# A change to a kernel

A Trainium2 kernel in Tile. Each change is traced through the code before it is run; then its result is given, and at the end why.

## The inputs

From the reference program:

~~~python
D_MODEL = 1024
BATCH = 1
SEQ = 512
DEPTH = 1
GRID_W = 64
HEAD_DIM = 64
NA_HEADS = 8
NA_KH_MAX = 8
NA_KW = 16
NA_QBLK = 16
NA_BAND = 2 * NA_KW
NA_W = NA_HEADS * HEAD_DIM
GQA_HEADS = 8
GQA_KV_HEADS = 2
GQA_QBLK = 128
ROPE_THETA = 10000.0
GQA_Q_W = GQA_HEADS * HEAD_DIM
GQA_KV_W = GQA_KV_HEADS * HEAD_DIM
MEM_TOKENS = 256
MEM_HEADS = 4
MEM_HEAD_DIM = 128
MEM_W = MEM_HEADS * MEM_HEAD_DIM
N_BRANCH = 3
BRANCH_WIDTH = 512
GATE_W = N_BRANCH * D_MODEL
IN_W = 3 * NA_W + GQA_Q_W + 2 * GQA_KV_W + MEM_W + GATE_W
N_EXPERTS = 16
EC_CAPACITY_FACTOR = 2
D_FF_EXPERT = 1024
LN_EPS = 1e-5
RMS_EPS = 1e-6
DN_ALPHA = (2 * DEPTH) ** 0.25
DN_BETA = (8 * DEPTH) ** -0.25
NEG_INF = -1e30
kernel_name = "hybrid_natten_gqa_mem_ec_moe_deepnorm"
_drawn_inputs = setup_inputs
def setup_inputs(seed: int = 0) -> dict:
    key = jax.random.key(seed)
    ks = jax.random.split(key, 20)
    def nrm(k, shape, scale):
        return jax.random.normal(k, shape, jnp.float32) * scale
    return {
        "x": nrm(ks[0], (BATCH, SEQ, D_MODEL), 1.0),
        "mem": nrm(ks[1], (BATCH, MEM_TOKENS, D_MODEL), 1.0),
        "w_in": nrm(ks[2], (DEPTH, D_MODEL, IN_W), D_MODEL ** -0.5),
        "b_gate": nrm(ks[3], (DEPTH, GATE_W), 0.1),
        "na_rpb": nrm(ks[4], (DEPTH, NA_HEADS, 2 * NA_KH_MAX - 1, 2 * NA_KW - 1), 0.05),
        "gqa_q_gain": 1.0 + nrm(ks[5], (DEPTH, HEAD_DIM), 0.1),
        "gqa_k_gain": 1.0 + nrm(ks[6], (DEPTH, HEAD_DIM), 0.1),
        "w_mem_kv": nrm(ks[7], (DEPTH, D_MODEL, 2 * MEM_W), D_MODEL ** -0.5),
        "w_branch": nrm(ks[8], (DEPTH, N_BRANCH, BRANCH_WIDTH, D_MODEL), BRANCH_WIDTH ** -0.5),
        "w_out": nrm(ks[9], (DEPTH, D_MODEL, D_MODEL), D_MODEL ** -0.5 * DN_BETA),
        "ln1_g": 1.0 + nrm(ks[10], (DEPTH, D_MODEL), 0.1),
        "ln1_b": nrm(ks[11], (DEPTH, D_MODEL), 0.02),
        "w_router": nrm(ks[12], (DEPTH, D_MODEL, N_EXPERTS), D_MODEL ** -0.5),
        "w_gate_up": nrm(ks[13], (DEPTH, N_EXPERTS, D_MODEL, 2 * D_FF_EXPERT), D_MODEL ** -0.5),
        "w_down": nrm(ks[14], (DEPTH, N_EXPERTS, D_FF_EXPERT, D_MODEL), D_FF_EXPERT ** -0.5 * DN_BETA),
        "ln2_g": 1.0 + nrm(ks[15], (DEPTH, D_MODEL), 0.1),
        "ln2_b": nrm(ks[16], (DEPTH, D_MODEL), 0.02),
    }
def setup_inputs(seed=0):
    import zlib
    import numpy as np
    out = dict(_drawn_inputs(seed))
    spreads = {}
    factors = {'b_gate': 8.0,
     'na_rpb': 26.693,
     'gqa_q_gain': 8.0,
     'gqa_k_gain': 8.0,
     'ln1_b': 2.799,
     'ln2_b': 2.869}
    for name, (base, spread) in spreads.items():
        noise = np.random.default_rng([zlib.crc32(name.encode()), seed]).standard_normal(out[name].shape)
        drawn = base * np.exp(spread * noise) if base else spread * noise
        out[name] = __import__('jax').numpy.asarray(drawn.astype(out[name].dtype))
    for name, factor in factors.items():
        out[name] = (out[name] * factor).astype(out[name].dtype)
    return out
~~~

## The kernel

This version passes the check below. Parts that the changes do not touch are left out, as marked.

~~~python
import math
from contextlib import ExitStack
import concourse.bass as bass
import concourse.tile as tile
from concourse import mybir
from concourse.masks import make_identity
from concourse._compat import with_exitstack
F32 = mybir.dt.float32
F32R = mybir.dt.float32r
F16 = mybir.dt.float16
I32 = mybir.dt.int32
AF = mybir.ActivationFunctionType
ALU = mybir.AluOpType
AX = mybir.AxisListType
PSUM = bass.MemoryType.PSUM
P = 128
D = 1024
S = 512
KD = 8
NT = 4
NEXP = 16
CAP = 64
DN_ALPHA = 2.0 ** 0.25
LN_EPS = 1e-5
RMS_EPS = 1e-6
# ... lines 26 to 32 stand in the diff
LAST_ROWS = "bf"
# ... lines 34 to 40 stand in the diff
N_SINGLE = 51
N_PAIR = N_SINGLE + len(RING) - len(ONCE)
# ... lines 43 to 49 stand in the diff
    order = []
    for e in range(NEXP):
        lead = {NEXP - 2: 3, NEXP - 1: 1}.get(e, 4)
        order += [("gu", e, k) for k in range(lead)]
        if e:
            order += [("dn", e - 1, k) for k in range(4)]
        order += [("gu", e, k) for k in range(lead, KD)]
    return order + [("dn", NEXP - 1, k) for k in range(4)]
def expert_loads():
    order = expert_order()
    leave = {t: order.index(("gu", e, 0)) for t, e in LEAVE.items()}
    free, loads, tag, i = list(RING), [], [], 0
    for n in range(len(order)):
        while free and i < len(order):
            most = [w for a, w in WIDTHS if i >= a][-1]
            group = [g for g in (QUADS if i >= N_PAIR else PAIRS) if free[0] in g]
# ... lines 66 to 73 left out
            loads.append((i, tags))
# ... lines 75 to 78 left out
        if t not in ONCE and not (t in LEAVE and n >= leave[t]):
            free.append(t)
# ... lines 81 to 83 left out
def layer_kernel(ctx: ExitStack, tc: tile.TileContext, xt, xn, first0, wu, bgate, rpb, gains, wrt,
# ... lines 85 to 94 left out
    mp = mixers.enter_context(tc.tile_pool(name="mp", bufs=1, reuse_waits="tile"))
    ps = ctx.enter_context(tc.tile_pool(name="ps", bufs=1, space=PSUM))
    ctx.enter_context(tc.manual_schedule())
    def R(tag, shape, name, dt=F32, bufs=None):
        return (rp if tag in STAY else mp).tile(shape, dt, name=name, tag=tag, bufs=bufs)
    for t in PLACES:
        for q in PAIRED.get(t, (t,)):
            R(q, [P, 1024 if t in PAIRED else 2048], f"place{q}")
# ... lines 103 to 114 left out
    def RH(tag, name, dt=F32R):
        return Halves(*(R(tag + c, [P, 4, S], name + c, dt) for c in "ab"))
    turn = {"S": 0, "T": 0}
# ... lines 118 to 126 left out
    def hi_lo(hi, lo, src):
        nc.scalar.copy(hi, src)
        nc.vector.tensor_tensor(lo, src, hi.bitcast(F32), op=ALU.subtract)
# ... lines 130 to 141 left out
            twins[tag] = [R(tag, [P, 2, 1024], f"{tag}_twin", dt), 0]
        t = twins[tag]
        t[1] += 1
        return t[0][:, (t[1] - 1) % 2]
    def hi_tile(i):
        return R(("hi", "hiB", "hi3")[i % 3], [P, 1024], f"whi{i}", F32R)
    class Stream:
        AHEAD_DMA = 2
        def __init__(self):
            self.nd = 0
            self.ns = 0
# ... lines 153 to 166 stand in the diff
            else:
                t = twin("raw")
            nc.sync.dma_start(t, wu[i])
            self.raw[i] = t
            self.nd += 1
            for f in after.pop(i, ()):
                f()
        def _split(self):
            i = self.ns
            if i >= self.nd:
                self._dma()
            raw = self.raw.pop(i)
            if i in HOMES:
                both = R(HOMES[i], [P, 2, 1024], f"whl{i}", F32R)
                hi, lo = both[:, 0], both[:, 1]
            else:
                hi = hi_tile(i)
                lo = lo_tile(i)
            hi_lo(hi, lo, raw)
            self.hl[i] = (hi, lo)
            self.ns += 1
        def prefetch(self, n=2):
            while self.ns < min(self.stop, self.used + n):
# ... lines 190 to 196 stand in the diff
                self._split()
            r = [self.hl.pop(self.used + j) for j in range(n)]
            self.used += n
            return r
    def lo_tile(i):
        if i % 3 == 2:
            return R("lo2", [P, 1024], f"wlo{i}", F32R)
        return twin("lo", F32R)
    after = {}
    ws = Stream()
    fr = [R(t, [P, 2, 768], f"first{j}") for j, t in enumerate(("A2", "Ma"))]
    fh = [R(t, [P, 2, 768], f"firsth{j}", F32R) for j, t in enumerate(("A3", "E0"))]
    fl = [R(t, [P, 2, 768], f"firstl{j}", F32R) for j, t in enumerate(("A4", "Mb"))]
# ... lines 210 to 218 left out
    xh = RH("G0", "xh")
    xl = RH("G1", "xl")
    xr = [R("A0", [P, 4, S], "xr0"), R("A1", [P, 4, S], "xr1")]
    def load_x(c):
        nc.sync.dma_start(xr[c // 2][:, 2 * (c % 2):2 * (c % 2) + 2], xt[:, 2 * c:2 * c + 2])
    for i in range(4):
        nc.sync.dma_start(fr[i // 2][:, i % 2], first0[:, i])
    ws.nd = 1
    for _ in range(5):
        ws._dma()
    for c in range(4):
        load_x(c)
        ws._dma()
    for i in range(4):
        hi_lo(fh[i // 2][:, i % 2], fl[i // 2][:, i % 2], fr[i // 2][:, i % 2])
    ws.hl[0] = None
    ws.ns = 1
    def split_x(c):
        hi_lo(xh[:, 2 * c:2 * c + 2], xl[:, 2 * c:2 * c + 2], xr[c // 2][:, 2 * (c % 2):2 * (c % 2) + 2])
# ... lines 238 to 251 left out
    bg_t = consts[:, 480:504]
    nc.sync.dma_start(bg_t, bgate)
    nc.gpsimd.tensor_scalar(bg_t, bg_t, 0.5, None, op0=ALU.mult)
# ... lines 255 to 268 left out
    def t_unit(acc, u, rh, rl):
        h = u[0].rearrange("p (k c) -> p k c", k=KD)
        lo = u[1].rearrange("p (k c) -> p k c", k=KD)
        t_piece(acc, lambda k: h[:, k], lambda k: lo[:, k], rh, rl, KD)
    def n_chunk(acc, us, ah, al, m, hooks={}):
        c = slice(m * P, (m + 1) * P)
        for k in range(KD):
            hooks.get(k, lambda: None)()
            h = us[k // 4][0].rearrange("p (k c) -> p k c", k=4)[:, k % 4]
            lo = us[k // 4][1].rearrange("p (k c) -> p k c", k=4)[:, k % 4]
            nc.tensor.matmul(acc, ah[:, k, c], h, start=(k == 0), stop=False)
            nc.tensor.matmul(acc, ah[:, k, c], lo, start=False, stop=False)
# ... lines 281 to 292 left out
    ST = {}
    def g_mem():
        ST["A5"] = R("A5", [P, 2, 1024], "mkzs")
        ST["A6"] = R("A6", [P, 2, 1024], "mvzs")
        mk = R("bf", [P, 2, 4, 256], "mkT", F32R)
        mv = ST["A6"][:, 0].rearrange("p (m f) -> p m f", m=2)
        qm = [R(t, [P, 4, S], f"qmT{t}", F32R) for t in ("A2", "Ma")]
        ST.update(mkT=mk, mv=mv, qmT=qm)
        def k_item(h):
            u, = ws.take()
            ws.prefetch()
# ... lines 304 to 310 left out
            yield
            hi_lo(mk[:, 0, h], mk[:, 1, h], acc[:, :256])
        def q_item(h):
            u, = ws.take()
            ws.prefetch()
            acc = PB("mm", f"qm{h}")
            t_unit(acc, u, xh, xl)
            yield
            nc.scalar.activation(qm[0][:, h], acc, AF.Copy, scale=1.0 / math.sqrt(128.0))
            nc.vector.scalar_tensor_tensor(qm[1][:, h], acc, 1.0 / math.sqrt(128.0), qm[0][:, h].bitcast(F32),
                                           op0=ALU.mult, op1=ALU.subtract)
        def v_item(q):
            us = ws.take(2)
            for m in range(2):
                acc = PB("mm", f"mv{q}{m}")
                n_chunk(acc[:, :256], us, memh, meml, m)
                ws.prefetch(1 + m)
                if q == 0:
                    split_x(2 + m)
                yield
                nc.scalar.copy(mv[:, m, q * 256:(q + 1) * 256], acc[:, :256])
        for h in range(4):
            yield from k_item(h)
        for q in range(2):
            yield from v_item(q)
        for h in range(4):
            yield from q_item(h)
# ... lines 338 to 340 left out
    def rope_stages(q, zs, nh, which):
# ... lines 342 to 351 left out
        def s2():
            nc.vector.tensor_reduce(ss, sq, axis=AX.X, op=ALU.add)
# ... lines 354 to 358 left out
        def s4(part):
            z2 = zs.rearrange("p m (h i two) -> p m h i two", i=32, two=2)
            u2 = sqf[:, :n * 64].rearrange("p (m h i two) -> p m h i two", m=NT, i=32, two=2)
            t2 = t.rearrange("p (m h i two) -> p m h i two", m=NT, i=32, two=2)
# ... lines 363 to 365 left out
            if part == 0:
                for i in range(2):
                    nc.vector.tensor_tensor(t2[:, :, :, :, i], z2[:, :, :, :, i], cb, op=ALU.mult)
                    nc.vector.tensor_tensor(u2[:, :, :, :, i], z2[:, :, :, :, 1 - i], sb, op=ALU.mult)
            else:
                for i, op in enumerate((ALU.subtract, ALU.add)):
                    nc.vector.tensor_tensor(d2[:, :, :, :, i], t2[:, :, :, :, i], u2[:, :, :, :, i], op=op)
# ... lines 373 to 380 left out
        def sk(g):
            if not kT:
                kT.append(heads_T(0))
# ... lines 384 to 386 left out
            for o in (0, 64):
                nc.vector.tensor_tensor(klo[o:o + 64, g], src, khh[o:o + 64, g].bitcast(F32), op=ALU.subtract)
        def sq_(pair):
            hp = 2 * (q - 1) + pair
            tp = heads_T(pair)
            for h in range(2):
                src = tp[h * 64:h * 64 + 64]
                d = ST["qs"][hp // 2][:, 2 * (hp % 2) + h]
                hb = 64 * (hp // 2)
                lb = 64 - hb
                nc.scalar.copy(d[hb:hb + 64], src)
                nc.vector.tensor_tensor(d[lb:lb + 64], src, d[hb:hb + 64].bitcast(F32), op=ALU.subtract)
# ... lines 399 to 402 left out
    def g_gqa():
        kk = R("A7", [P, 4, S], "kk", F32R)
        b1t = R("B1", [P, 2, 1024], "vgt")
        vg = b1t[:, 0, :512].rearrange("p (m f) -> p m f", m=NT)
        ST.update(khh=kk[:, 0:2], klo=kk[:, 2:4], vg=vg, qs=(R("A4", [P, 4, S], "qs0", F32R), R("A8", [P, 4, S], "qs1", F32R)),
                  rope=(R("VS", [P, 1024], "ropesq"), b1t[:, 1]), zr=R("B0", [P, 2, 1024], "ropeout"))
        for q in range(3):
            us = ws.take(2)
            zs = ST["A5" if q % 2 else "A6"][:, 1, :512 if q == 0 else 1024].rearrange("p (m c) -> p m c", m=NT)
            for m in range(NT):
                acc = PB("mm", f"gq{q}{m}")
                n_chunk(acc[:, :256], us, xh, xl, m)
                ws.prefetch(2 if m == NT - 1 else 1)
                yield
# ... lines 417 to 422 left out
    def g_na_v():
        v = R("B0", [P, NT, S], "v_na")
        ST["v_na"] = v
        us = ws.take(4)
        for m in range(NT):
            acc = PB("mm", f"nv{m}")
            c = slice(m * P, (m + 1) * P)
            for k in range(KD):
                h, lo = (x.rearrange("p (k c) -> p k c", k=2)[:, k % 2] for x in us[k // 2])
                nc.tensor.matmul(acc, xh[:, k, c], h, start=(k == 0), stop=False)
                nc.tensor.matmul(acc, xh[:, k, c], lo, start=False, stop=False)
                nc.tensor.matmul(acc, xl[:, k, c], h, start=False, stop=(k == KD - 1))
                if k % 4 == 3:
                    if k == 3 and m:
                        ws.prefetch(min(m, 2))
                    yield
            nc.scalar.copy(v[:, m], acc)
        vs = R("VS", [P, 3, S], "v_shift")
        ST["v_shift"] = vs
        nc.sync.dma_start(vs[0:64], v[64:128, 0:3])
        nc.sync.dma_start(vs[64:128], v[0:64, 1:4])
# ... lines 444 to 453 stand in the diff
        t4 = spare.rearrange("p (k c) -> p k c", k=4)
        def split(i, tag, t):
            both = R(tag, [P, 2, 4, 256], f"mx{i}", F32R)
            mixed[f"t{i}"] = both[:, 0], both[:, 1]
            nc.scalar.copy(both[:, 0], t)
            nc.gpsimd.tensor_tensor(both[:, 1], t, both[:, 0].bitcast(F32), op=ALU.subtract)
# ... lines 460 to 466 stand in the diff
        mixed["raw4"] = t4
    def mix_last():
        mixed["t4"] = quarter(xh.t[0], 1), quarter(xl.t[0], 1)
        hi_lo(*mixed["t4"], mixed.pop("raw4"))
        mixed["x11"] = quarter(xh.t[0], 0), quarter(xl.t[0], 0)
        for c in range(2):
            mixed[f"x2{c + 1}"] = quarter(xh.t[1], c), quarter(xl.t[1], c)
    class Couple:
        def __init__(self, p):
            self.p = p
            ws.ahead()
# ... lines 478 to 487 stand in the diff
                lo = R("lo2", [P, 1024], f"wlo{self.p}{n}", F32R) if i == 2 else twins["lo"][0][:, i]
                hl = R(("hi", "hiB", "hi3")[i], [P, 1024], f"whi{self.p}{n}", F32R), lo
            hi_lo(*hl, src.rearrange("p h c -> p (h c)"))
            self.cells[n] = hl
        def sums_pool(self):
            a, b, t = self.a, self.b, self.sums
            nc.gpsimd.tensor_tensor(t[:, 0], b[:, 0], b[:, 1], op=ALU.add)
            nc.gpsimd.tensor_tensor(b[:, 0], a[:, 0], b[:, 0], op=ALU.subtract)
        def first(self):
            self.cell("a", self.a)
            nc.vector.tensor_tensor(self.sums[:, 1], self.sums[:, 0], self.a[:, 0], op=ALU.subtract)
        def second(self):
            self.cell("c", self.sums)
        def third(self):
            self.cell("b", self.b)
        def last_sum(self):
            nc.vector.tensor_tensor(self.a[:, 1], self.a[:, 1], self.sums[:, 1], op=ALU.subtract)
        def fourth(self):
            self.cells["d"] = tuple(ST["rest"][:, self.p % 2, i] for i in range(2))
            hi_lo(*self.cells["d"], self.a[:, 1])
    def block(acc, cell, half, x, first=False, last=False):
        wh, wl = (w[:, half * 512:half * 512 + 512].rearrange("p (k c) -> p k c", k=4) for w in cell)
        th, tl = mixed[x]
        for k in range(4):
            nc.tensor.matmul(acc, wh[:, k], th[:, k], start=first and k == 0, stop=False)
            nc.tensor.matmul(acc, wh[:, k], tl[:, k], start=False, stop=False)
            nc.tensor.matmul(acc, wl[:, k], th[:, k], start=False, stop=last and k == 3)
    def g_couple(name, c, nxt, evx, evy):
        cells = c.cells
        x, y = (PB("mm", f"{name}{i}") for i in "xy")
        x0, x1, y0, y1 = x[:, :256], x[:, 256:], y[:, :256], y[:, 256:]
        xs, ys = ST["kept"][:, :512], ST["kept"][:, 512:1024]
        nxt(0)
        block(x0, cells["a"], 0, "x11", first=True)
        block(x1, cells["c"], 0, "t1", last=True)
        nc.scalar.copy(xs, x)
        nxt(1)
        block(y0, cells["c"], 1, "t2", first=True)
        block(y1, cells["b"], 1, "t4", last=True)
        nc.scalar.copy(ys, y)
        for i, j in ((ys[:, :256], xs[:, :256]), (xs[:, 256:], ys[:, :256]), (ys[:, 256:], ys[:, :256])):
            nc.gpsimd.tensor_tensor(i, i, j, op=ALU.add)
        nxt(2)
        yield
        block(x0, cells["a"], 1, "x21", first=True)
        block(x1, cells["d"], 0, "x22", last=True)
        nc.vector.tensor_tensor(x, x, xs, op=ALU.add)
        nxt(3)
        block(y0, cells["b"], 0, "t3", first=True, last=True)
        yield
        evx(x)
        nc.vector.tensor_tensor(y1, y0, xs[:, 256:], op=ALU.add)
        nc.vector.tensor_tensor(y0, y0, ys[:, 256:], op=ALU.add)
        evy(y)
    def gate_out(g, j, dst):
        return lambda acc: nc.scalar.activation(dst(), acc, AF.Tanh, bias=bg_t[:, g * 8 + j:g * 8 + j + 1], scale=0.5)
    def gate_piece(g, j, dst):
        u, = ws.take()
# ... lines 546 to 552 stand in the diff
        lo = u[1].rearrange("p (k c) -> p k c", k=4)[:, :, jj * P:(jj + 1) * P]
        t_piece(acc, lambda k: h[:, k], lambda k: lo[:, k], yh, yl, 4)
        return acc
    def g_branch(g, first, pre=None):
        if first:
            ST["macc"] = RH("M", "macc", F32)
        macc = ST["macc"]
        for jp in range(4):
            th = []
# ... lines 562 to 577 stand in the diff
                yield
                if first:
                    nc.vector.scalar_tensor_tensor(macc[:, j], th[jj], 1.0, acc, op0=ALU.add, op1=ALU.mult)
                else:
                    tmp = R("tmp", [P, S], f"tm{g}{j}", bufs=2)
                    nc.vector.scalar_tensor_tensor(tmp, th[jj], 1.0, acc, op0=ALU.add, op1=ALU.mult)
                    nc.gpsimd.tensor_tensor(macc[:, j], macc[:, j], tmp, op=ALU.add)
            if pre:
                yield from pre(jp)
    def g_na_qk(hp):
        if hp == 0:
            ST["nqk"] = R("A0", [P, 4, S], "nqk", F32R)
            ST["nklo"] = R("A1", [P, 2, S], "nklo", F32R)
        st, klo = ST["nqk"], ST["nklo"]
        for i in range(2):
            u, = ws.take()
            ws.prefetch()
            acc = PB("mm", f"nqk{hp}{i}")
            t_unit(acc, u, xh, xl)
            yield
            for h in range(2):
                hb = 64 * h
                lb = 64 - hb
                src = acc[hb:hb + 64]
                if i == 0:
                    q = st[:, h]
                    nc.scalar.activation(q[hb:hb + 64], src, AF.Copy, scale=0.125)
                    nc.vector.scalar_tensor_tensor(q[lb:lb + 64], src, 0.125, q[hb:hb + 64].bitcast(F32),
                                                   op0=ALU.mult, op1=ALU.subtract)
                else:
                    k = st[:, 2 + h]
                    nc.scalar.copy(k[hb:hb + 64], src)
                    nc.scalar.copy(k[lb:lb + 64], src)
                    for o in (hb, lb):
                        nc.vector.tensor_tensor(klo[o:o + 64, h], src, k[o:o + 64].bitcast(F32), op=ALU.subtract)
    def g_na_gates():
        sg = ST["sg"] = []
# ... lines 615 to 637 stand in the diff
        nc.vector.reciprocal(rc, sm)
        for h in range(2):
            nc.vector.tensor_scalar(heads(h), heads(h), rc[:, h:h + 1], None, op0=ALU.mult)
    class MemUnit:
        GROUP = 1
        def __init__(self, hp, m):
            self.hp, self.m = hp, m
        def S(self):
            self.s = PB("S", f"ms{self.hp}{self.m}", (P, 2, 256))
            for h in range(2):
                hh = 2 * self.hp + h
# ... lines 649 to 653 left out
        def soft(self):
# ... lines 655 to 657 left out
            nc.vector.tensor_reduce(nm, self.s, axis=AX.X, op=ALU.max, negate=True)
            for h in range(2):
                nc.scalar.activation(self.p[:, h], self.s[:, h], AF.Exp, bias=nm[:, h:h + 1],
# ... lines 661 to 663 left out
        def T(self):
            self.t = PB("T", f"mt{self.hp}{self.m}", (P, 4, P))
            for i in range(4):
                nc.tensor.transpose(self.t[:, i], self.p[:, i // 2, (i % 2) * P:(i % 2 + 1) * P], ident)
        def tev(self):
            self.pt = twin("PT")[:, :512].rearrange("p (k c) -> p k c", k=4)
            nc.vector.tensor_copy(self.pt, self.t)
        def PV(self, _):
            self.y = PB("Y", f"my{self.hp}{self.m}", (P, 2, P))
            for h in range(2):
                hh = 2 * self.hp + h
# ... lines 675 to 677 left out
        def yev(self, _):
            yh, yl = ST["y2"]
            d = (slice(None), slice(2 * self.hp, 2 * self.hp + 2), slice(self.m * P, (self.m + 1) * P))
            hi_lo(yh[d], yl[d], self.y)
    class GqaUnit:
        GROUP = 2
        def __init__(self, hp, m):
            self.hp, self.m = hp, m
        def S(self):
            self.s = []
            for h in range(2):
                g = self.hp // 2
                tok = slice(self.m * P, (self.m + 1) * P)
                q = ST["qs"][g][:, 2 * (self.hp % 2) + h, tok]
                s = PB("S", f"gs{self.hp}{self.m}{h}")
                nc.tensor.matmul(s, q, ST["khh"][:, g], start=True, stop=False)
                nc.tensor.matmul(s, q, ST["klo"][:, g], start=False, stop=True)
                self.s.append(s)
        def soft(self):
# ... lines 697 to 699 left out
            for h in range(2):
                nc.vector.tensor_reduce(nm[:, h:h + 1], self.s[h], axis=AX.X, op=ALU.max, negate=True)
                nc.scalar.activation(self.p[:, h], self.s[h], AF.Exp, bias=nm[:, h:h + 1],
# ... lines 703 to 705 left out
        def T(self):
            self.t = []
            for h in range(2):
                t = PB("T", f"gt{self.hp}{self.m}{h}", (P, 4, P))
                for kc in range(4):
                    nc.tensor.transpose(t[:, kc], self.p[:, h, kc * P:(kc + 1) * P], ident)
                self.t.append(t)
        def tev(self):
            self.pt = twin("PT").rearrange("p (h k c) -> p h k c", h=2, k=4)
            nc.vector.tensor_copy(self.pt[:, 0], self.t[0])
            nc.scalar.copy(self.pt[:, 1], self.t[1])
        def PV(self, group):
            self.y = PB("Y", f"gy{self.hp}{self.m}")
            kvh = self.hp // 2
            for j, u in enumerate(group):
                for kc in range(4):
                    for h in range(2):
                        nc.tensor.matmul(self.y[h * 64:h * 64 + 64, j * P:(j + 1) * P],
                                         ST["vg"][:, kc, kvh * 64:kvh * 64 + 64], u.pt[:, h, kc],
                                         start=(kc == 0), stop=(kc == 3))
        def yev(self, group):
            yh, yl = ST["y1"]
            n = len(group) * P
            d = (slice(None), self.hp, slice(self.m * P, self.m * P + n))
            hi_lo(yh[d], yl[d], self.y[:, :n])
    def na_bias(hp):
        bf = bias[:, :768].rearrange("p (h r c) -> p h r c", h=2, r=8)
        for bq in range(2):
            for c in range(8):
                p0 = bq * 64 + c
                nc.sync.dma_start(bf[p0:p0 + 57:8], bass.AP(
                    tensor=rpb.tensor, offset=rpb.offset + 2 * hp * 8 * 63 + 15 - 8 * bq - c,
                    ap=[[64 * 63, 8], [63, 16], [1, 48]]))
        bm = R("A8" if hp % 2 == 0 else "B1", [P, 2, 3, 256], f"bm{hp}")
        for ty in range(3):
            for h in range(2):
                nc.gpsimd.tensor_tensor(
                    bm[:, h, ty].rearrange("p (b r c) -> p r b c", b=4, r=8),
                    bf[:, h, :, 16 - 8 * ty:48 - 8 * ty].rearrange("p r (b c) -> p r b c", b=4),
                    mask_t[:, ty, None, :].to_broadcast([P, 8, 32]).rearrange("p r (b c) -> p r b c", b=4),
                    op=ALU.add)
        ST[f"bm{hp}"] = bm
    class NaUnit:
        BLK = (0, 1, 3, 4)
        GROUP = 2
        def __init__(self, hp, cp2):
            self.hp, self.cp2 = hp, cp2
            self.id = f"{hp}{cp2}"
        def S(self):
            self.s = [PB("S", f"ns{self.id}{h}", (P, 2, 256)) for h in range(2)]
# ... lines 756 to 763 left out
        def soft(self):
# ... lines 765 to 767 left out
            bm = ST[f"bm{self.hp}"]
            for h in range(2):
                nc.vector.tensor_tensor(self.p[:, h], self.s[h], bm[:, h, self.cp2:self.cp2 + 2], op=ALU.add)
                nc.vector.tensor_reduce(nm[:, h], self.p[:, h], axis=AX.X, op=ALU.max, negate=True)
                for i in range(2):
                    nc.scalar.activation(self.p[:, h, i], self.p[:, h, i], AF.Exp, bias=nm[:, h, i:i + 1],
# ... lines 774 to 786 left out
        def tev(self):
            self.pt = twin("PT").rearrange("p (h k c) -> p h k c", h=2, k=4)
# ... lines 789 to 794 left out
        def products(self, y):
            for i in range(2):
                cb = 2 * self.cp2 + i
                for kc in range(2):
# ... lines 799 to 802 left out
                    for h in range(2):
                        hh = 2 * self.hp + h
                        nc.tensor.matmul(y[h * 64:h * 64 + 64, i], vt[:, hh * 64:hh * 64 + 64],
                                         self.pt[:, h, 2 * i + kc], start=(kc == 0), stop=(kc == 1))
        def yev(self, group):
            yh, yl = ST["y0"]
            n = 2 * len(group)
            d = (slice(None), self.hp, slice(2 * self.cp2 * P, (2 * self.cp2 + n) * P))
            hi_lo(yh[d].rearrange("p (i c) -> p i c", i=n), yl[d].rearrange("p (i c) -> p i c", i=n), self.y[:, :n])
    class Attn:
# ... lines 813 to 818 left out
        def step(self):
# ... lines 820 to 825 left out
            if u:
                u.S()
# ... lines 828 to 846 left out
        def drain(self):
            while self.step():
                pass
    at = Attn()
    def run(gen, every=0.0, delay=0):
        acc = -every * delay
        for _ in gen:
            acc += every
            while acc >= 1.0:
                acc -= 1.0
                at.step()
            if bg:
                bg.pop(0)()
    class Ring:
        def __init__(self):
            self.order = expert_order()
            self.loads = expert_loads()
            self.free = set(RING)
# ... lines 865 to 870 left out
            self.limit = N_SINGLE
        def group(self, groups, limit):
            self.limit = limit
            self.pairs = {t: (f"W{PAIRS.index(g[:2])}", 2048 * len(g), 2048 * j) for g in groups for j, t in enumerate(g)}
            self.upto(len(self.order))
        def place(self, tags, name):
            if self.pairs and tags[0] in self.pairs:
                tag, size, at = self.pairs[tags[0]]
                if at == 0:
                    self.wide = R(tag, [P, size], name)
                return self.wide[:, at:at + 2048 * len(tags)]
            return R(tags[0], [P, 2048], name)
        def load(self):
# ... lines 884 to 891 left out
            else:
                full = self.place(tags, name)
# ... lines 894 to 904 left out
        def upto(self, n):
            while self.loads and self.n < n and self.free.issuperset(self.loads[0][1]) and self.n < self.limit:
                self.load()
        def more(self, limit):
            self.upto(min(limit, self.n + 1))
# ... lines 910 to 917 left out
    for i in range(3):
        after[N_UNITS - 12 + i] = [lambda: ring.more(3)]
    after[N_UNITS - 8] = [lambda: ring.more(10)] * 4
    after[N_UNITS - 7] = [lambda: ring.more(10)] * 3
    run(g_mem())
    ST["y2"] = (R("A0", [P, 4, S], "ymh", F32R), R("A1", [P, 4, S], "yml", F32R))
    at.add([MemUnit(hp, m) for hp in range(2) for m in range(NT)])
    run(g_gqa(), 0.85)
    at.drain()
    dump("ymh", ST["y2"][0].bitcast(F32))
    ST["y1"] = (R("A2", [P, 4, S], "ygh", F32R), R("A3", [P, 4, S], "ygl", F32R))
    at.add([GqaUnit(hp, m) for hp in range(4) for m in range(NT)])
    run(g_branch(2, True), 1.0, 4)
    run(g_na_v(), 1.0)
# ... lines 932 to 940 stand in the diff
    ST["y0"] = (R("A5", [P, 4, S], "ynh", F32R), R("A6", [P, 4, S], "ynl", F32R))
    def between(jp):
        while at.units:
            at.step()
        if jp < 3:
            na_bias(jp + 1)
            yield from g_na_qk(jp + 1)
            at.add([NaUnit(jp + 1, i) for i in range(2)])
    run(g_branch(1, False, between), 0.5)
    rt = R("bf", [P, 32, 64], "rt")
# ... lines 951 to 978 left out
    def router_scale():
        nc.vector.tensor_reduce(fold, ident.rearrange("p (j e) -> p e j", e=32)[:, :NEXP], axis=AX.X, op=ALU.add)
        for i, w in enumerate((wg_t, wb_t)):
            nc.vector.tensor_tensor(w, wr_t, lnT[:, i, :, None].to_broadcast([P, KD, NEXP]), op=ALU.mult)
            nc.vector.tensor_reduce(wsum[:, i], w.rearrange("p k e -> p e k"), axis=AX.X, op=ALU.add)
    def router_sums():
        wps.append(PB("S", "wps")[:, :2 * NEXP])
# ... lines 986 to 991 left out
    run(g_na_gates(), 1.0)
# ... lines 993 to 995 left out
    mhl = [R(t, [P, 2, KD, P], f"mhl{m}", F32R) for m, t in enumerate(("G0a", "G0b", "G1a", "G1b"))]
    macc = ST["macc"]
    def g_na_proj():
        for jp in range(4):
            u, = ws.take()
            ws.prefetch()
            for jj in range(2):
                j = 2 * jp + jj
                acc = proj_piece(u, jj, *ST["y0"], f"pr0{j}")
                yield
                tmp = R("tmp", [P, S], f"tm0{j}", bufs=2)
                nc.vector.scalar_tensor_tensor(tmp, ST["sg"][j // 4][:, j % 4], 1.0, acc, op0=ALU.add, op1=ALU.mult)
                nc.vector.tensor_tensor(tmp, tmp, macc[:, j], op=ALU.add)
                for m in range(NT):
                    nc.scalar.copy(mhl[m][:, 0, j], tmp[:, m * P:(m + 1) * P])
                    nc.gpsimd.tensor_tensor(mhl[m][:, 1, j], tmp[:, m * P:(m + 1) * P], mhl[m][:, 0, j].bitcast(F32),
                                            op=ALU.subtract)
# ... lines 1013 to 1015 left out
    def load_x1(h):
        X1.append(R("M" + "ab"[h], [P, 2, D], f"x1{h}"))
# ... lines 1018 to 1020 left out
    for i, f in enumerate((lambda: load_x1(0), lambda: load_x1(1), lambda: ring.more(11), lambda: ring.more(12),
                           lambda: ring.more(13))):
        after[N_UNITS - 5 + i] = [f]
    run(g_na_proj())
# ... lines 1025 to 1060 left out
    def row_scale(ms, nq):
# ... lines 1062 to 1064 left out
        yield
        nc.vector.tensor_scalar(rs_v[:, c], mvs[:, c, 1], 4.0 * LN_EPS, None, op0=ALU.add)
        rsqrt_pool(rs_y[:, c], rs_v[:, c])
        yield
    def affinity(ms):
# ... lines 1070 to 1074 left out
        nc.vector.tensor_reduce(nmx[:, c], lgA[:, c], axis=AX.X, op=ALU.max, negate=True)
        for m in ms:
            nc.scalar.activation(ex[m], lgA[:, m], AF.Exp, bias=nmx[:, m:m + 1], accum_out=sme[:, m:m + 1])
        yield
# ... lines 1079 to 1081 left out
        yield
# ... lines 1083 to 1102 left out
    def x1_norm(m):
        scaled = dict(bias=nb_t[:, m:m + 1], scale=r13[:, m:m + 1])
# ... lines 1105 to 1115 left out
    def x1_low(m):
        for t, c in zip(normed.pop(m), COLS):
            nc.gpsimd.tensor_tensor(part(1, m)[:, c], t, part(0, m)[:, c], op=ALU.subtract)
    def wo_part(acc, m, u, kp, c, n, hooks={}):
        h, lo = (x.rearrange("p (k c) -> p k c", k=2) for x in u)
        for k in range(2):
# ... lines 1122 to 1124 left out
            nc.tensor.matmul(acc, mhl[m][:, 0, kk], lo[:, k, c:c + n], start=False, stop=False)
            nc.tensor.matmul(acc, mhl[m][:, 1, kk], h[:, k, c:c + n], start=False, stop=(kk == KD - 1))
    accs = [PB(("mm", "mm", "mm", "Y")[m], f"wo{m}") for m in range(NT)]
    for kp in range(4):
        u, = ws.take()
        ws.prefetch(2)
# ... lines 1131 to 1139 left out
    us = ws.take(2)
    ws.prefetch(2)
    us += ws.take(2)
    ring.upto(N_EARLY + 6)
    def w_rest(m, c, n, q, hooks={}):
        acc = PB("S", f"woc{m}{c}")
# ... lines 1146 to 1148 left out
    def rounds(src, lead, dst, back):
        for r in range(8):
            win = src[:, lead - 8 * (r + 1) if lead else 0:]
            b = 56 - 8 * r if back else 8 * r
            t = fresh[:, b:b + 8] if back and r == 0 else dst[:, b:b + 8]
            old = fresh[:, 56:] if lead and r == 0 else win
            nc.vector.max(out=t, in_=old)
            yield
            if r < 7:
                nc.vector.match_replace(out=win, in_to_replace=t, in_values=old, imm_value=-1.0)
                yield
# ... lines 1160 to 1184 left out
    def third():
        r_fold(2)
        steps(f2, seg, seg, f2, seg, seg, seg)
    w_rest(3, 256, 256, 2, {1: third, 4: lambda: r_transpose(3, 4, 2)})
# ... lines 1189 to 1205 left out
    def split_aff():
# ... lines 1207 to 1210 left out
        nc.gpsimd.tensor_tensor(b, a, aff3[:, :, :, 0], op=ALU.subtract)
        nc.scalar.copy(aff3[:, :, :, 1], b)
        nc.gpsimd.tensor_tensor(aff3[:, :, :, 2], b, aff3[:, :, :, 1], op=ALU.subtract)
    keep_warm(29)
    ring.upto(len(RING))
    dump("aff", aff)
    all_of(rounds(a23, 64, top, False))
    rev = PB("S", "rev")[:NEXP, :64]
# ... lines 1219 to 1221 left out
    nc.vector.tensor_reduce(cut, rev, axis=AX.X, op=ALU.min)
    thp = PB("S", "thp")
# ... lines 1224 to 1228 left out
    cnp = PB("S", "cnp", (P, NT, 2, NEXP))
    def count(a, b, block, first=False):
        nc.tensor.matmul(a.rearrange("p m a e -> p (m a e)"), tri_t[:, block], b.rearrange("p m a e -> p (m a e)"),
                         start=first, stop=False)
# ... lines 1233 to 1270 left out
    def gather_block(pr, f):
# ... lines 1272 to 1275 left out
        g = PB({3: "S", 4: "T"}.get(f, "mm"), f"ga{pr}{f}", ix=int(pr == 0))[:, :P]
# ... lines 1277 to 1281 left out
        if f % 2:
            nc.scalar.activation(xs[:, f], g, AF.Identity, bias=lnT[:, 1, f:f + 1], scale=gT[:, f:f + 1])
        else:
            nc.vector.tensor_scalar(xs[:, f], g, gT[:, f:f + 1], lnT[:, 1, f:f + 1], op0=ALU.mult, op1=ALU.add)
    def gather_gates(pr):
# ... lines 1287 to 1293 left out
        for j in range(2):
            for b in (0, 64):
                nc.vector.tensor_reduce(gw[b:b + 64, j:j + 1], gp[j * 64:j * 64 + 64, 3 * j:3 * j + 3], axis=AX.X, op=ALU.add)
# ... lines 1297 to 1302 left out
    def gate_up(e, ks):
        pr, i = divmod(e, 2)
        if ks[0] == 0:
            GU[e] = tuple(PB(t, f"{n}{e}", ix=0 if e == NEXP - 1 and t == "S" else e % 2) for t, n in (("S", "g"), ("T", "u")))
# ... lines 1307 to 1324 left out
    def act_h(e):
        g, u = GU.pop(e)
        HT[e] = th = R("t", [P, 512], f"h{e}")
        nc.scalar.activation(th, g, AF.Tanh, scale=0.5)
# ... lines 1329 to 1345 left out
    def products(e, ys, first, hooks={}):
        hT = HT.pop(e)
        for k in range(4):
            w = ring.get("dn", e, k)
            for j in range(2):
                hooks.get((k, j), lambda: None)()
                hf, c = divmod(2 * k + j, 4)
                for o in range(2):
                    nc.tensor.matmul(ys[o][o * 64:o * 64 + 64], hT[:, c, hf * 64:hf * 64 + 64],
                                     w[j][:, o * 512:(o + 1) * 512],
                                     start=(first and k == 0 and j == 0), stop=(k == 3 and j == 1))
            ring.done("dn", e, k)
    def down(e):
# ... lines 1359 to 1361 left out
        if ep == 0:
            both = R("lo", [P, 2, D], f"y{pr}", F32R)
# ... lines 1364 to 1370 left out
    def slots_T(pr, other):
        gp = PB("S", f"gT{pr}", (P, NT, P), ix=other)
# ... lines 1373 to 1378 left out
    def acc_of(m):
        if m // 2 not in ACC:
            ACC[m // 2] = R("G1a" if m < 2 else "G1b", [P, 2, D], f"acc{m // 2}")
# ... lines 1382 to 1388 left out
    class Residual:
# ... lines 1390 to 1397 left out
        def add(self, h):
            c = slice(h * 512, (h + 1) * 512)
            for mp in range(2):
                hi, lo = parts(mp)
                nc.vector.tensor_tensor(self.part(mp, h), hi[:, :, c], lo[:, :, c], op=ALU.add)
        def scale(self, h):
# ... lines 1404 to 1410 left out
    def combine(pr, other, banks={3: "S", 4: "T"}):
# ... lines 1412 to 1435 left out
    def last_tables():
        ids = (ident[:, 0:64], ident[:, 64:128])
        for h in range(2):
            c = slice(h * 64, h * 64 + 64)
            nc.vector.tensor_tensor(ST["pair"][:, c], ids[0], ids[1], op=ALU.add)
            nc.vector.tensor_tensor(ST["diff"][:, c], ids[h], ids[1 - h], op=ALU.subtract)
# ... lines 1442 to 1448 left out
        ST.update(half=half, base=base)
# ... lines 1450 to 1452 left out
    def last_own():
# ... lines 1454 to 1458 left out
        yield
        at = PB("S", "rowat", ix=1)
# ... lines 1461 to 1465 left out
    class Rows:
        def __init__(self):
            self.sums, self.sq = (late_small(2 * NT).rearrange("p (o m) -> p o m", o=2) for _ in range(2))
# ... lines 1469 to 1499 left out
        def down(self):
            ys = PB("Y", f"y{E - 1}a"), PB("T", f"y{E - 1}b", ix=0)
            self.yy = R("lo", [P, 2, D], "ye", F32R)[:, 0]
# ... lines 1503 to 1505 left out
        def combine(self, m):
            for o, (_, c) in enumerate(HALVES):
# ... lines 1508 to 1510 left out
                nc.vector.scalar_tensor_tensor(a, a, 1.0, cb, op0=ALU.mult, op1=ALU.add, accum_out=self.sums[:, o, m:m + 1])
            nm = self.nm[:, m:m + 1]
            nc.vector.tensor_scalar(nm, self.sums[:, 0, m:m + 1], self.sums[:, 1, m:m + 1], -1.0 / D, op0=ALU.add, op1=ALU.mult)
            for o, (_, c) in enumerate(HALVES):
                nc.scalar.activation(ST["junk"], acc_of(m)[:, c], AF.Square, bias=nm, accum_out=self.sq[:, o, m:m + 1])
# ... lines 1516 to 1529 left out
    def last_rows(h, hT):
# ... lines 1531 to 1543 left out
        nc.vector.scalar_tensor_tensor(x, fin, t[:, 0:1], ST["gB"], op0=ALU.subtract, op1=ALU.mult)
        nc.vector.scalar_tensor_tensor(x, x, y, ST["bB"], op0=ALU.mult, op1=ALU.add)
        nc.gpsimd.indirect_dma_start(out.rearrange("p m (h n) -> (p m h) n", h=2),
                                     bass.IndirectOffsetOnAxis(ap=ST["rowat"], axis=0), x, None,
                                     bounds_check=2 * S - 1, oob_is_err=False)
# ... lines 1549 to 1555 left out
    for e in range(NEXP):
        if e == 0:
            for k in range(KD):
# ... lines 1559 to 1561 left out
                elif k == KD - 2:
                    gather_gates(0)
        elif e < NEXP - 2:
            odd = e % 2
            if e == 3:
                mixers.close()
                wide = ExitStack()
                mp = wide.enter_context(tc.tile_pool(name="wp", bufs=1, reuse_waits="tile"))
                ring.group(PAIRS, N_PAIR)
            for k in range(4):
                if k == 3:
# ... lines 1573 to 1577 left out
                    if e == 2:
                        res.rows(0)
                        res.rows(1, (("S", 1), ("T", 1)))
# ... lines 1581 to 1594 left out
            if e == 2:
                res.scale(0)
                res.scale(1)
# ... lines 1598 to 1605 left out
            if e == 4:
                wide.close()
                mp = ctx.enter_context(tc.tile_pool(name="qp", bufs=1, reuse_waits="tile"))
                ring.group(QUADS, len(ring.order))
            for k in range(4, KD):
                gate_up(e, (k,))
        elif e == NEXP - 2:
            gate_up(e, (0,))
            ST["fin"] = PB("S", "fin", ix=1)
# ... lines 1615 to 1662 left out
def _expert_stream(gu, dn):
# ... lines 1664 to 1667 left out
    for i, tags in expert_loads():
        blocks.append(np.concatenate([unit[order[j][0]](*order[j][1:]) for j in range(i, i + len(tags))], -1).reshape(-1))
    return np.concatenate(blocks)
def _prep(inp):
# ... lines 1672 to 1685 left out
    def pu(g, jp):
        return w_br[g][:, jp * 256:(jp + 1) * 256].reshape(4, 128, 256).swapaxes(0, 1).reshape(128, 1024)
# ... lines 1688 to 1693 left out
    for jp in range(4):
        units += [gate(2, 2 * jp), gate(2, 2 * jp + 1), pu(2, jp)]
    units += [wide(w_in, 1024, kp) for kp in range(4)]
    qk = lambda hp: [tu(w_in, hp * 128), tu(w_in, 512 + hp * 128)]
    units += qk(0)
    for jp in range(4):
        units += [gate(1, 2 * jp), gate(1, 2 * jp + 1), pu(1, jp)]
        if jp < 3:
            units += qk(jp + 1)
# ... lines 1703 to 1716 left out
    for ty in range(3):
        v = -8 * ty + np.arange(32)[None, :]
        lo = s - 8
        lo = np.maximum(lo, 0) if ty == 0 else (np.minimum(lo, 0) if ty == 2 else lo)
# ... lines 1721 to 1744 left out
def kernel(**inputs):
# ... lines 1746 to 1751 left out
    for name in _ORDER:
        a = np.ascontiguousarray(prep[name])
        arrays[f"in_{name}"] = a
        args.append(nc.dram_tensor(f"in_{name}", a.shape, mybir.dt.from_np(a.dtype), kind="ExternalInput").ap())
    args.append(nc.dram_tensor("out_0", (128, 4, 1024), F32, kind="ExternalOutput").ap())
# ... lines 1757 to 1761 left out
~~~

## The check

Each version is built for the chip and then run in the instruction-level simulator with its race detector on. The run must end, and the outputs must be finite and agree with the reference within bounds. A version can fail by a data race, a semaphore race, a deadlock, NaN or inf, wrong values, a read of memory that it has not written, or a refusal by the build. The simulator fills memory that was never written with NaN and refuses most reads of bytes that still belong to an earlier tile. Tile gives a tile its slot at its first write; tiles of one tag take their slots in the order in which the code first writes them, while other ready work may be reordered; a deadlock over slots is found when the kernel is built. The race detector takes semaphore waits and drains, with what follows from them, as order. Queue order serves between TensorE's matmuls and transposes, except in the row-tile case below; on another engine it does not order a compute instruction's write after an earlier compute instruction's read, whatever the distance. It also counts as data races, when nothing orders them, two engines on one PSUM bank and 32-partition quadrant, reads included; two matmuls from different row tiles of one tiling mode into one bank and quadrant; and two Pool instructions in which different Q7 cores both read or both write the same 16 partitions, the cores being counted from each operand's start partition. A wait on an engine's compute instruction covers its earlier compute instructions. Most reads of SBUF or PSUM bytes last written under another tensor's name are refused, padding included.

## Change 1, to the kernel above

~~~diff
--- before.py
+++ after.py
@@ -26,7 +26,7 @@
 NEG = -1e30
 RSQRT_SEED = float(0x5F3759DF)
 N_UNITS = 74
-RING = ("P", "PT", "B1", "E0", "A4", "A2", "A3", "A0", "A8", "A1", "A5", "A6", "B0", "VS", "raw", "G0a", "G0b", "G1a", "lo", "X",
+RING = ("P", "PT", "B1", "E0", "A4", "A2", "A3", "A0", "B0", "A1", "A5", "A6", "A8", "VS", "raw", "G0a", "G0b", "G1a", "lo", "X",
         "A7", "G1b", "N", "bf")
 ONCE = ("G1a", "G1b", "lo")
 LEAVE = {"N": 10, "bf": 10}
@@ -34,7 +34,7 @@
 OWN_ROWS = "N"
 PAIRED = {"X": ("hi3", "lo2"), "N": ("hm", "hiB")}
 STAY = ("Ma", "Mb", "hi", "t", "tmp", "oh", "lo", "G1a", "G1b")
-QUADS = (("A3", "A0", "A8", "A1"), ("A5", "A6", "B0", "VS"), ("raw", "G0a", "G0b", "X"), ("P", "PT", "B1", "E0"))
+QUADS = (("A3", "A0", "B0", "A1"), ("A5", "A6", "A8", "VS"), ("raw", "G0a", "G0b", "X"), ("P", "PT", "B1", "E0"))
 PAIRS = tuple(q[i:i + 2] for q in QUADS for i in (0, 2)) + (("A4", "A2"),)
 QUADS += PAIRS[-1:]
 PLACES = QUADS[0] + QUADS[1] + QUADS[2] + ("A7", "N", "bf") + QUADS[3] + QUADS[4]
@@ -43,7 +43,7 @@
 WIDTHS = ((0, 1), (N_SINGLE, 2), (N_PAIR, 4), (112, 2), (182, 1))
 N_EARLY = 12
 HOMES = {30: "E0", 31: "A5", 32: "A6", 33: "bf", N_UNITS - 1: "A7"}
-COUPLES = range(54, 62, 2)
+COUPLES = range(56, 62, 2)
 X_SCALE = 1024.0
 A_SCALE = 16384.0
 def expert_order():
@@ -153,14 +153,14 @@
             self.used = 0
             self.raw = {}
             self.hl = {}
-            self.stop = COUPLES[0]
+            self.stop = self.limit = COUPLES[0]
         def _dma(self):
             i = self.nd
             if 2 <= i < 10:
                 if i % 2 == 0:
                     self.wide = R(("A7", "A8", "B0", "B1")[i // 2 - 1], [P, 2, 1024], f"raw{i}")
                 t = self.wide[:, i % 2]
-            elif i - i % 2 in COUPLES[1::2]:
+            elif i - i % 2 in COUPLES[::2]:
                 if i % 2 == 0:
                     self.wide = R("B1", [P, 2, 1024], f"raw{i}")
                 t = self.wide[:, i % 2]
@@ -190,7 +190,7 @@
                 self._split()
             self.ahead()
         def ahead(self):
-            while self.nd < min(N_UNITS, self.ns + self.AHEAD_DMA):
+            while self.nd < min(self.limit, self.ns + self.AHEAD_DMA):
                 self._dma()
         def take(self, n=1):
             while self.ns < self.used + n:
@@ -444,10 +444,12 @@
     def quarter(t, c):
         return t[:, :, c * 256:c * 256 + 256]
     mixed = {}
+    xq = []
+    def load_x_again():
+        for h in range(2):
+            xq.append(R(("A5", "A6")[h], [P, 4, S], f"xq{h}"))
+            nc.sync.dma_start(xq[h], xt[:, 4 * h:4 * h + 4])
     def mix_x():
-        xq = [R(t, [P, 4, S], f"xq{t}") for t in ("A5", "A6")]
-        for h in range(2):
-            nc.sync.dma_start(xq[h], xt[:, 4 * h:4 * h + 4])
         x11, x12, x21, x22 = (quarter(xq[h], c) for h in range(2) for c in range(2))
         t12 = R("A7", [P, 2, 4, 256], "mix12")
         t1, t2 = t12[:, 0], t12[:, 1]
@@ -460,7 +462,7 @@
         nc.vector.tensor_tensor(t1, x12, x11, op=ALU.subtract)
         nc.vector.tensor_tensor(t2, x22, t1, op=ALU.subtract)
         nc.vector.tensor_tensor(t4, x21, t2, op=ALU.subtract)
-        nc.gpsimd.tensor_tensor(x12, x22, x12, op=ALU.subtract)
+        nc.vector.tensor_tensor(x12, x22, x12, op=ALU.subtract)
         split(1, "E0", t1)
         split(2, "A4", t2)
         split(3, "A7", x12)
@@ -478,10 +480,10 @@
             i = COUPLES[p]
             self.a, self.b = (ws.raw.pop(j).rearrange("p (h c) -> p h c", h=2) for j in (i, i + 1))
             self.cells = {}
-            self.sums = (ST["kept"][:, 1024:] if p else spare).rearrange("p (h c) -> p h c", h=2)
+            self.sums = ST["kept"][:, 1024:].rearrange("p (h c) -> p h c", h=2)
         def cell(self, n, src):
             i = "acb".index(n)
-            if self.p % 2:
+            if self.p % 2 == 0:
                 both = R(("A2", "A0", "A3")[i], [P, 2, 1024], f"whl{self.p}{n}", F32R)
                 hl = both[:, 0], both[:, 1]
             else:
@@ -546,7 +548,7 @@
         ws.prefetch()
         acc = PB("mm", f"gate{g}{j}")
         t_unit(acc, u, xh, xl)
-        return lambda: nc.scalar.activation(dst, acc, AF.Tanh, bias=bg_t[:, g * 8 + j:g * 8 + j + 1], scale=0.5)
+        return lambda: gate_out(g, j, dst)(acc)
     def proj_piece(u, jj, yh, yl, nm):
         acc = PB("mm", nm)
         h = u[0].rearrange("p (k c) -> p k c", k=4)[:, :, jj * P:(jj + 1) * P]
@@ -562,16 +564,11 @@
             for jj in range(2):
                 t = hm[:, :S] if jj else R("t", [P, S], f"th{g}{jp}{jj}")
                 th.append(t)
-                ev = gate_piece(g, 2 * jp + jj, t)
+                ev = gate_piece(g, 2 * jp + jj, lambda t=t: t)
                 yield
                 ev()
             u, = ws.take()
             ws.prefetch()
-            if g == 1 and jp == 3:
-                mix_last()
-                ST["couple"] = c = Couple(0)
-                for f in (c.sums_pool, c.first, c.second, c.last_sum):
-                    f()
             for jj in range(2):
                 j = 2 * jp + jj
                 acc = proj_piece(u, jj, *ST[f"y{g}"], f"pr{g}{j}")
@@ -615,23 +612,35 @@
         def place(j):
             def f():
                 if j % 4 == 0:
-                    sg.append(R(("B0", "VS")[j // 4], [P, 4, S], f"sg{j // 4}"))
+                    sg.append(R(("A8", "VS")[j // 4], [P, 4, S], f"sg{j // 4}"))
                 return sg[j // 4][:, j % 4]
             return f
         ST["kept"] = R("A1", [P, 2048], "kept")
-        ST["rest"] = R("A8", [P, 2, 2, 512], "rest", F32R)
-        c = ST["couple"]
-        c.third()
+        c, ws.limit = None, N_UNITS
+        for j in range(2):
+            ev = gate_piece(0, j, place(j))
+            if j == 0:
+                c = Couple(0)
+                c.sums_pool()
+                c.first()
+            else:
+                c.second()
+                c.third()
+            yield
+            ev()
+        mix_last()
+        ST["rest"] = R("B0", [P, 2, 2, 512], "rest", F32R)
+        c.last_sum()
         c.fourth()
-        for p in range(4):
+        for p in range(3):
             ws.ns = ws.used = COUPLES[p] + 2
-            if p < 3:
+            if p < 2:
                 n = Couple(p + 1)
                 nxt = [then(n.sums_pool, n.first), n.second, n.third, then(n.last_sum, n.fourth)]
             else:
                 ws.stop = N_UNITS
                 nxt = [lambda: ws.prefetch(1), lambda: None, lambda: ws.prefetch(2), lambda: None]
-            yield from g_couple(f"gate0{p}", c, lambda i: nxt[i](), *(gate_out(0, j, place(j)) for j in (2 * p, 2 * p + 1)))
+            yield from g_couple(f"gate0{p}", c, lambda i: nxt[i](), *(gate_out(0, j, place(j)) for j in (2 * p + 2, 2 * p + 3)))
             c = n
     def recip_norm(pt, sm, heads):
         rc = small([P, 2], "rc")
@@ -932,9 +941,10 @@
     at.drain()
     bias = R("bf", [P, 2048], "bias")
     spare = bias[:, 768:1792]
+    load_x_again()
     na_bias(0)
+    run(g_na_qk(0))
     mix_x()
-    run(g_na_qk(0))
     at.add([NaUnit(0, i) for i in range(2)])
     dump("vg", ST["vg"]); dump("v_na", ST["v_na"])
     dump("ygh", ST["y1"][0].bitcast(F32))
~~~

### Trace

1. The hunks in order.
 - `RING`, `QUADS`: tags A8 and B0 trade places.
 - `COUPLES` becomes 56, 58, 60.
 - `Stream`: new `limit`; the B1 raws go to `COUPLES[::2]`; `ahead` is capped by `limit`.
 - `mix_x`: the loads of A5/A6 move into `load_x_again`; the x12 subtraction moves from Pool to Vector.
 - `Couple`: `sums` is always in `kept` (A1); the parity of the cell tags flips.
 - `gate_piece` takes a callable.
 - `g_branch`: `mix_last` and `Couple(0)` are removed.
 - `g_na_gates`: two plain gates, then `mix_last`, then three couples; `sg` in A8/VS, `rest` in B0.
 - Caller: `load_x_again` before `na_bias(0)`, `g_na_qk(0)` before `mix_x`.

2. Tag swap. `rest` was in A8 at ring index 8 and is now in B0 at index 8. `sg[0]` was in B0 at index 12 and is now in A8 at index 12. `ring.more(10)` reaches index 9 and `ring.more(13)` index 12, so each load meets the same kind of tenant as before. All these tags are 2048 words, so no space total changes. Before the gates, A8 held `bm2` and B0 `v_na`; the readers of `bm2` are issued in branch 1, and the last products on `v_na` by the `at.step()` calls at the two plain-gate yields, so both come before the new tile on their tag. This closes.

3. Unit numbers. Mem takes 12 units, GQA 6 (18), branch 2 12 (30), `g_na_v` 30-33, qk(0) 34-35, branch 1 with its qk items 36-53, gates 54-61, projection 62-65, output 66-73. The total is 74 = `N_UNITS`. Units 54 and 55 therefore become plain gates j = 0, 1. `gate_piece` reads a unit as eight k-blocks of 128 columns; `Couple` reads the same 1024 columns as two halves of four k-blocks. The two readings agree. Host lines for the units are left out.

4. Does a raw tile arrive before `Couple(0)` pops it? In branch 1, `limit` = 56 holds `nd` at 56. In the gates `ws.limit = N_UNITS`; `gate_piece(0, 0)` takes 54, prefetches until `ns` = 56, and `ahead` loads 56 and 57 into B1 (56 is in `COUPLES[::2]`). The pops succeed. First trip, p = 0: `ns` = 58, `Couple(1)` loads 58, 59 into the raw twin. At p = 1 `ns` = 60, and `Couple(2)` loads 60, 61 into B1. Last trip, p = 2: `ns` = 62, `stop` = 74, `prefetch(1)` splits 62. Output indices are 2p+2 and 2p+3, thus 2 to 7; `sg[1]` is appended at j = 4 before j = 5 needs it. No fault here.

5. Cells. Couple 56 uses A2, A0, A3, as it did at the old p = 1. Those tags held `ygh`, `nqk` and `ygl`, whose readers are issued by the end of branch 1. Couple 58 uses hi, hiB, hi3, the lo twins and lo2, after plain gates 54 and 55. `rest[:, p % 2]` alternates 0, 1, 0. `kept` is made before `Couple(0)`, and its columns 1024 on are written by `sums_pool` before `first` reads them. `last_sum` comes after `mix_last` and before `fourth`, and `sums` is not rewritten until `nxt(0)`.

6. Vector in place of Pool on x12. The write of x12 follows a Vector read of x12 in `t1 = x12 - x11`. Is it ordered? `t2` reads t1 and `t4` reads t2; each read-after-write needs a completion wait or an explicit drain, as the Trainium skill's VectorE page says the DRAIN after every DVE op does not make one safe. By t4 the t1 operation is complete, and the x12 write is behind t4's wait. Output equals an input element for element. This suspicion is answered by the chain of reads.

7. `load_x_again`. A5 and A6 were homes of units 31 and 32, last read by the matmuls of `g_na_v`, which is run before. `y0` takes A5/A6 later and is first written in `yev`, after `mix_x` is issued. Operands are SBUF only, legal for Vector and Pool.

8. `mix_last` and xh. It overwrites `quarter(xh.t[0], 1)`. Gates 54 and 55 read all of xh, and their matmuls are issued before `mix_last`, so the write waits on them by a dependency on the same tile.

9. The source of `mix_last`. `hi_lo(*mixed["t4"], mixed.pop("raw4"))` reads raw4, which is `spare.rearrange(...)`, and `spare = bias[:, 768:1792]`, a view of the tile `bias` on tag bf. Earlier, `mix_last` stood in `g_branch(1)` at jp = 3, and couple 0's `sums` in `spare` were also last read there, by `last_sum`. Thus every reader of `bias` was issued before `rt = R("bf", [P, 32, 64], "rt")`, which follows `run(g_branch(1, False, between), 0.5)`. After the change the couple sums are gone from `spare`, but raw4 is still there, and `mix_last` runs inside `run(g_na_gates(), 1.0)`, later than `rt`.

10. What does a write of `rt` before `mix_last` do? Both tiles are of tag bf; `rt` gets the slot at its first write, and that needs the release of `bias`, which depends on all accessors, now including the ScalarE copy and the Vector subtract of `mix_last`. If `rt` is written earlier in the code, the write waits for readers that the manual schedule places behind it. On the Vector queue the subtract then stands behind an instruction that waits for it. That is a cycle over the slot, found at build.

11. When is `rt` first written? The writes are in left-out lines (951 to 978 and others). The printed lines show `rt` made just after the last old reader of `bias`, followed by the router definitions `router_scale` and `router_sums`. `run` calls `bg.pop(0)()` at each yield, so two background items may run at the two plain-gate yields, before `mix_last`. That `rt` holds router tables loaded or scaled there cannot be read off directly; the printed position of the allocation makes it likely.

12. Correction to the reach of step 10: if `rt` is first written only after the gates, raw4 is intact and nothing blocks. The race detector and the stale-byte check would then find nothing there either, since the slot stays with `bias`.

13. Weighing. Stream counts, tag swap, couples and the Vector change all close. One access does not: `mix_last` reads `bias` on bf after `rt` has been set up on the same one-slot tag. The forecast is a slot deadlock reported when the kernel is built, with a pass possible only if no write to `rt` comes before `mix_last`.

Verdict before the run: it deadlocks (chance of passing: 34 in 100).

### Result

The version deadlocked.

~~~text
DeadlockException: Deadlock detected!
Tile rt_3498 (needed by I-3501, InstDMACopy from kernel.py::963) is waiting for a slot of tag 'bf' of pool 'mp' (bufs=1); all of that tag's slots are held by bias_2362.
If the tiles on a line above must be live at the same time, raise bufs= for their tag or give some of them another tag.
  line 1767, in kernel: with tile.TileContext(nc) as tc:
~~~

## Trying a fix

Steps 9 and 10 found it: `bias_2362` is the tile behind `raw4`, and `rt_3498` waits for its one `bf` slot at DMA I-3501, line 963. A repair must keep the t4 values off `bf` before `rt`; `kept` columns 0 to 1023 are unused until the first `g_couple`.

~~~diff
--- before.py
+++ after.py
@@ -616,5 +616,4 @@
                 return sg[j // 4][:, j % 4]
             return f
-        ST["kept"] = R("A1", [P, 2048], "kept")
         c, ws.limit = None, N_UNITS
         for j in range(2):
@@ -958,4 +957,8 @@
             at.add([NaUnit(jp + 1, i) for i in range(2)])
     run(g_branch(1, False, between), 0.5)
+    ST["kept"] = R("A1", [P, 2048], "kept")
+    raw4 = ST["kept"][:, :1024].rearrange("p (k c) -> p k c", k=4)
+    nc.vector.tensor_copy(raw4, mixed["raw4"])
+    mixed["raw4"] = raw4
     rt = R("bf", [P, 32, 64], "rt")
     aff, pos = (cp.tile([P, NT, NEXP], F32, name=n) for n in ("aff", "pos"))
~~~

The Vector copy becomes the last access to `bias`, so `rt` can take `bf`. `sums` uses columns 1024 on, and `xs` and `ys` overwrite the copied values only after `mix_last`. No space total changes. The new risk is the earlier claim of A1: `nklo` must have no later reader, which is likely since `between` empties `at.units` at jp 3. Another fault hidden in the moved B0 or A8 tenants remains possible, but a pass is favoured. Chance of passing: 82 in 100.

The patched version passed the check.

The run confirms that `rt` gets its slot once the t4 values have moved to `kept`, and that the early claim of A1 is accepted. The patch cures the fault: no access to `bias` is left after `rt`. The word "must" before the patch was too strong, since the message also names more slots or another tag as remedies. It costs one more Vector copy, and `rt` now also waits for that copy and so for the last reader of `nklo`. That `nklo` has no later reader rested partly on left-out lines. The patched version was not run on a chip.

## Why change 1 failed

The check's text says that a tile takes its slot at its first write. On a one-slot tag that write waits for every access to the earlier tile. Before the change, `mix_last` stood in `g_branch` at `g == 1 and jp == 3`, so all readers of `bias` came before `rt`. After it, the two reads of `raw4` in `mix_last` come in the code after the first write of `rt`, the DMA that the message names. Why those two reads cannot finish first is not printed: they likely stand behind that write, directly or through later loads.

On a chip. The build stops while the instructions are being ordered, so no program exists and nothing reaches a chip.

The trace in hindsight. The forecast was right, and steps 9 and 10 decided it. The message does not show step 10's "On the Vector queue the subtract then stands behind an instruction that waits for it"; the waiting instruction that it names is an `InstDMACopy`. Step 4 says that gate 54 "prefetches until `ns` = 56"; branch 1's last prefetch, with `used` = 54 and `stop` = 56, has already brought `ns` to 56. Steps 10 and 11 rested on left-out lines, and step 11's background items were a guess. The result closes step 12's doubt: in the code the first write of `rt` comes before the last readers of `bias`. The unit count of 74 and the ring indices recount correctly. The trace named no second fault, and the patched version showed none.

To carry over. When an access through a view moves later in the code, find the tile behind the view and check whether a tile that needs the same slot is first written between the old place and the new one.
